# A change to a kernel

A Trainium2 kernel in Tile. Each change is traced through the code before it is run; then its result is given, and at the end why.

## The inputs

From the reference program:

~~~python
D_MODEL = 1024
BATCH = 1
SEQ = 2048
DEPTH = 1
N_MIXERS = 3
HEAD_DIM = 64
N_HEADS = D_MODEL // HEAD_DIM
REL_BUCKETS = 32
REL_MAX_DIST = 2048
Q_BLOCK = 128
LN_EPS = 1e-5
GLA_HEADS = 4
GLA_DK = D_MODEL // 2 // GLA_HEADS
GLA_DV = D_MODEL // GLA_HEADS
GLA_GATE_RANK = 16
GLA_TAU = 16.0
GLA_CHUNK = 64
GLA_IN = 2 * GLA_HEADS * GLA_DK + 2 * GLA_HEADS * GLA_DV + GLA_GATE_RANK
NSA_KV_GROUPS = 4
NSA_Q_PER_KV = N_HEADS // NSA_KV_GROUPS
CMP_LEN = 32
CMP_STRIDE = 16
CMP_HIDDEN = 256
SEL_LEN = 64
SEL_TOP = 16
WIN_LEN = 512
NSA_IN = N_HEADS * HEAD_DIM + 6 * NSA_KV_GROUPS * HEAD_DIM + 3 * N_HEADS
DIL_GROUPS = ((128, 1), (512, 4), (2048, 16))
DIL_IN = len(DIL_GROUPS) * 3 * N_HEADS * HEAD_DIM
D_FF = 2816
CONV_W = 3
DN_ALPHA = (2 * DEPTH) ** 0.25
DN_BETA = (8 * DEPTH) ** -0.25
kernel_name = "hybrid_gla_nsa_dilated_deepnorm"
_drawn_inputs = setup_inputs
def setup_inputs(seed: int = 0) -> dict:
    key = jax.random.key(seed)
    keys = iter(jax.random.split(key, 32))
    def nrm(shape, std):
        return std * jax.random.normal(next(keys), shape, jnp.float32)
    n_a, n_b, n_c = (len(range(m, DEPTH, N_MIXERS)) for m in range(N_MIXERS))
    D = D_MODEL
    hd = N_HEADS * HEAD_DIM
    return {
        'x': nrm((BATCH, SEQ, D), 1.0),
        'c': nrm((BATCH, D), 1.0),
        'rel_table': nrm((REL_BUCKETS, N_HEADS), 0.5),
        'mod_w': nrm((DEPTH, 2, D, 3 * D), 0.5 * D ** -0.5),
        'mod_b': nrm((DEPTH, 2, 3 * D), 0.02),
        'ln_g': 1.0 + nrm((DEPTH, 2, D), 0.02),
        'ln_b': nrm((DEPTH, 2, D), 0.02),
        'gla_w_in': nrm((n_a, D, GLA_IN), D ** -0.5),
        'gla_w_a2': nrm((n_a, GLA_GATE_RANK, GLA_HEADS * GLA_DK), GLA_GATE_RANK ** -0.5),
        'gla_b_a': nrm((n_a, GLA_HEADS * GLA_DK), 0.1),
        'gla_norm_g': 1.0 + nrm((n_a, GLA_DV), 0.02),
        'gla_w_o': nrm((n_a, GLA_HEADS * GLA_DV, D), DN_BETA * (GLA_HEADS * GLA_DV) ** -0.5),
        'nsa_w_in': nrm((n_b, D, NSA_IN), D ** -0.5),
        'nsa_cmp_pe': nrm((n_b, 2, CMP_LEN, HEAD_DIM), 0.1),
        'nsa_cmp_w1': nrm((n_b, 2, CMP_LEN * HEAD_DIM, CMP_HIDDEN), (CMP_LEN * HEAD_DIM) ** -0.5),
        'nsa_cmp_b1': nrm((n_b, 2, CMP_HIDDEN), 0.02),
        'nsa_cmp_w2': nrm((n_b, 2, CMP_HIDDEN, HEAD_DIM), CMP_HIDDEN ** -0.5),
        'nsa_w_o': nrm((n_b, hd, D), DN_BETA * hd ** -0.5),
        'dil_w_in': nrm((n_c, D, DIL_IN), D ** -0.5),
        'dil_w_o': nrm((n_c, hd, D), DN_BETA * hd ** -0.5),
        'ffn_w_up': nrm((DEPTH, D, 2 * D_FF), D ** -0.5),
        'ffn_conv_w': nrm((DEPTH, CONV_W, D_FF), CONV_W ** -0.5),
        'ffn_conv_b': nrm((DEPTH, D_FF), 0.02),
        'ffn_w_down': nrm((DEPTH, D_FF, D), DN_BETA * D_FF ** -0.5),
    }
def setup_inputs(seed=0):
    import zlib
    import numpy as np
    out = dict(_drawn_inputs(seed))
    spreads = {}
    factors = {'gla_b_a': 3.161, 'gla_norm_g': 21.464, 'ffn_conv_b': 8.0}
    for name, (base, spread) in spreads.items():
        noise = np.random.default_rng([zlib.crc32(name.encode()), seed]).standard_normal(out[name].shape)
        drawn = base * np.exp(spread * noise) if base else spread * noise
        out[name] = __import__('jax').numpy.asarray(drawn.astype(out[name].dtype))
    for name, factor in factors.items():
        out[name] = (out[name] * factor).astype(out[name].dtype)
    return out
~~~

## The kernel

This version passes the check below. Parts that the changes do not touch are left out, as marked.

~~~python
from contextlib import ExitStack
import concourse.bass as bass
import concourse.tile as tile
from concourse import mybir
from concourse.masks import make_identity
from concourse._compat import with_exitstack
F32 = mybir.dt.float32
F32R = mybir.dt.float32r
U32 = mybir.dt.uint32
AF = mybir.ActivationFunctionType
ALU = mybir.AluOpType
PSUM = bass.MemoryType.PSUM
DRAM = bass.MemoryType.DRAM
P = 128
D = 1024
S = 2048
KT = D // P
NH = 4
DV = 256
TB = 512
NTB = S // TB
# ... lines 22 to 56 left out
):
    nc = tc.nc
    load = nc.sync.dma_start
    store = nc.sync.dma_start
    const = ctx.enter_context(tc.tile_pool(name="const", bufs=1))
    smp = ctx.enter_context(tc.tile_pool(name="smp", bufs=6))
    rawp = ctx.enter_context(tc.tile_pool(name="rawp", bufs=4))
    hlp = ctx.enter_context(tc.tile_pool(name="hlp", bufs=4))
    t2p = ctx.enter_context(tc.tile_pool(name="t2p", bufs=5))
    zp = ctx.enter_context(tc.tile_pool(name="zp", bufs=4))
    ps = ctx.enter_context(tc.tile_pool(name="ps", bufs=1, space=PSUM))
    dram = ctx.enter_context(tc.tile_pool(name="dram", bufs=1, space=DRAM))
# ... lines 69 to 74 left out
    def psum(tag, bufs=1):
        return ps.tile([P, 512], F32, tag=tag, name="ps_" + tag, bufs=bufs)
    def raw_tile(name="raw"):
        return rawp.tile([P, 1024], F32, tag="raw", name=name)
# ... lines 79 to 89 left out
    def split(h, l, src, lsrc=None):
        accs["copy"] = nc.scalar.copy(h, src)
        if "last" in accs:
            order(accs["copy"], accs["last"])
        return nc.vector.tensor_tensor(l, src if lsrc is None else lsrc, h.bitcast(F32), op=ALU.subtract)
    def mm3(po, a, b, first, last, resumed=False):
        nc.tensor.matmul(po, a[0], b[0], start=first, stop=False, skip_group_check=resumed)
        nc.tensor.matmul(po, a[0], b[1], start=False, stop=False, skip_group_check=resumed)
        return nc.tensor.matmul(po, a[1], b[0], start=False, stop=last, skip_group_check=resumed)
    stream = []
# ... lines 100 to 106 left out
    def load_unit():
        src = stream[len(stream_loads)][0]
        raw = src() if callable(src) else raw_tile()
        stream_loads.append(None if callable(src) else load(raw, src))
        loaded.append(raw)
    def issue(n):
        while len(issued) < min(n, len(stream), stop[0]):
            src, keep_in, kept, gate = stream[len(issued)]
# ... lines 115 to 121 left out
            raw = loaded.pop(0)
            hl = hl_tile()
            if gate is not None:
                rv = raw.rearrange("p (k c) -> p k c", k=2)
                nc.vector.tensor_tensor(rv, rv, gate()[:, None, :].to_broadcast([P, 2, 512]), op=ALU.mult)
            accs["hl"] = split(hl[:, 0], hl[:, 1], raw)
# ... lines 128 to 168 left out
    zn_d = [dram.tile([P, D], F32, name=f"zn_d{i}") for i in range(S // P)]
    hc_d = [[dram.tile([P, NP, 512], F32, name=f"hc_d{h}_{i}") for i in range(7)] for h in range(2)]
# ... lines 171 to 173 left out
    xt_d = [[[dram.tile([P, 1024], F32, name=f"xt_d{h}_{i}_{r}") for r in range(2)] for i in range(7)] for h in range(2)]
    wq_d = [dram.tile([P, 2, 1024], F32, name=f"wq_d{n}") for n in range(16)]
    wvc_d = [[dram.tile([P, 1024], F32, name=f"wvc_d{i}_{q}") for q in range(2)] for i in range(7)]
    waw_d = dram.tile([P, 1024], F32, name="waw_d")
    a3_d = [dram.tile([96, TB], F32, name=f"a3_d{t}") for t in range(NTB)]
    xm1_d = [[dram.tile([P, 1024], F32, name=f"xm1_d{t}_{r}") for r in range(4)] for t in range(NTB)]
    xt1_d = [[dram.tile([P, 1024], F32, name=f"xt1_d{i}_{r}") for r in range(2)] for i in range(7)]
    v_d = [[[dram.tile([P, 1024], F32, name=f"v_d{t}_{s}_{c}") for c in range(2)] for s in range(4)] for t in range(NTB)]
    r_d = [[dram.tile([P, 1024], F32, name=f"r_d{t}_{h}") for h in range(NH)] for t in range(NTB)]
    qk_d = [[dram.tile([P, 1024], F32, name=f"qk_d{t}_{h}") for h in range(NH)] for t in range(NTB)]
    e_d = [[dram.tile([P, 1024], F32, name=f"e_d{t}_{h}") for h in range(NH)] for t in range(NTB)]
    g_d = [[dram.tile([P, 1024], F32, name=f"g_d{t}_{h}") for h in range(NH)] for t in range(NTB)]
    xm2_d = [[dram.tile([P, 2, TB], F32, name=f"xm2_d{t}_{k}") for k in range(4)] for t in range(NTB)]
    G2_d = dram.tile([P, D], F32, name="G2_d")
    def mod_load(t, s, pr, q):
        src = mws[s, 2 * pr:2 * pr + 2, q // 2, :, q % 2 * 512:q % 2 * 512 + 512]
        load(t.rearrange("p (k c) -> p k c", k=2), src.rearrange("k p c -> p k c"))
    def mod_row(raws, dk):
        return raws[dk // 2].rearrange("p (k d c) -> p k d c", k=2, d=2)[:, :, dk % 2]
    def mod_row1(s, pr, raws, after):
        accs[s, pr] = t2p.tile([P, 2, 256], F32, tag="t2", name="macc")
        order(nc.scalar.activation(accs[s, pr], mod_row(raws, 0), AF.Copy, scale=cs[:, 0:1]), after)
    def mod_acc(s):
        return t2p.tile([P, 2, 256], F32, tag="t2", name="macc")
    def mod_cols(s, pr, qs, raws=None, rows=range(KT), seq=None, after=None):
        if raws is None or s == 1:
            raws = {} if raws is None else raws
            for q in qs:
                raws[q] = raw_tile("mraw")
                mod_load(raws[q], s, pr, q)
        for dk in rows:
# ... lines 205 to 208 left out
            if dk == 0:
                accs[s, pr] = mod_acc(s)
                i = nc.vector.tensor_scalar(accs[s, pr], wk, sc, None, op0=ALU.mult)
            else:
                acc = accs[s, pr]
                i = nc.vector.scalar_tensor_tensor(acc, wk, sc, acc, op0=ALU.mult, op1=ALU.add)
# ... lines 215 to 220 left out
    def mod_fin(s, pr, pm=None):
        acc = accs.pop((s, pr))
# ... lines 223 to 225 left out
        for c in range(4):
            mm = nc.tensor.matmul(pm[:, c:c + 1], acc[:, c // 2, c % 2 * P:c % 2 * P + P], one,
# ... lines 228 to 230 left out
    def gate_step(s, dk, gs):
        if dk == 0:
            gs["acc"] = gp.tile([P, D], F32, tag="G", name="G")
        acc = gs["acc"]
        raw = z_tile("graw") if s == 0 else raw_tile("graw")
        load(raw, mwg[s, dk])
        if dk == 0:
            nc.vector.tensor_scalar(acc, raw, cs[:, 0:1], None, op0=ALU.mult)
        else:
            nc.vector.scalar_tensor_tensor(acc, raw, cs[:, dk:dk + 1], acc, op0=ALU.mult, op1=ALU.add)
    def gate_end(s, gs):
        mb = raw_tile("graw")
        load(mb, mbg[s:s + 1].partition_broadcast(P))
        for hf in range(2):
            pm = psum("w", 4)
            sl = slice(hf * 512, hf * 512 + 512)
            nc.tensor.matmul(pm, ones, gs["acc"][:, sl], start=True, stop=True)
            nc.vector.scalar_tensor_tensor(gs["acc"][:, sl], pm, 1.0, mb[:, sl], op0=ALU.add, op1=ALU.add)
    X_AT = ((0, 0), (1, 0), (1, 1), (0, 1))
    def x_raw(hf, n, pr, r):
        half, b = X_AT[n]
        load(r, xm2_d[2 * hf + b][2 * half + pr].rearrange("p k t -> p (k t)"))
    def x_pre(hf, pr):
        b11, b21, b22, b12 = [(raw_tile if hf == 0 else z_tile)("xp") for _ in range(4)]
        for n, r in ((0, b11), (3, b12), (2, b22), (1, b21)):
            x_raw(hf, n, pr, r)
        sub = lambda o, a, b: nc.vector.tensor_tensor(o, a, b, op=ALU.subtract)
        sub(b11, b12, b11)
        store(xt_d[hf][4][pr], b11)
        sub(b12, b22, b12)
        store(xt_d[hf][6][pr], b12)
        sub(b22, b22, b11)
        store(xt_d[hf][5][pr], b22)
        sub(b21, b21, b22)
        store(xt_d[hf][3][pr], b21)
    PROD = (0, 1, 5, 4, 6, 3, 2)
    def u_tile(up, name="U"):
        return up.tile([P, 1032], F32, tag="U", name=name, bufs=2)
    def x_stage(up, hf, i):
        raws = []
        for pr in range(2):
            if hf == 0 and i in PROD[:4]:
                r = u_tile(up, "xs")[:, 0:1024]
            else:
                r = z_tile("xs")
            if i < 3:
                x_raw(hf, i, pr, r)
            else:
                load(r, xt_d[hf][i][pr])
            raws.append(r)
        return raws
    def x_tile(pool, i):
        tag = "xa" if i in PROD[:4] else "xb"
        return pool.tile([P, 2, 1024], F32R, tag=tag, name="xc", bufs=8 if tag == "xa" else 6)
    def x_fill(pool, X, i, raws, tiles=()):
        X[i] = []
        for pr in range(2):
            t = tiles[pr] if tiles else x_tile(pool, i)
            split(t[:, 0], t[:, 1], raws[pr])
            for k in range(2):
                X[i].append((t[:, 0, k * 512:k * 512 + 512], t[:, 1, k * 512:k * 512 + 512]))
    def add(eng, o, a, b, op=ALU.add):
        return eng.tensor_tensor(o, a, b, op=op)
    SUB = ALU.subtract
    lo, hi = slice(0, 512), slice(512, 1024)
    def w_load(hf, j):
        wu, wg = raw_tile("wu"), raw_tile("wg")
# ... lines 298 to 300 left out
    def w_sums1(W):
        if W["hf"] == 0:
            W["s3"] = t2p.tile([P, 512], F32, tag="t2", name="s3")
            add(nc.vector, W["s3"], W["wu"][:, lo], W["wg"][:, lo], SUB)
        add(nc.vector, W["wg"][:, lo], W["wg"][:, lo], W["wg"][:, hi])
    def w_h0(W):
        W["h0"] = hl_tile("h0")
        split(W["h0"][:, 0], W["h0"][:, 1], W["wu"])
    def w_sums2(W):
        if W["hf"] == 0:
            add(nc.vector, W["wu"][:, lo], W["wg"][:, lo], W["wu"][:, lo], SUB)
            add(nc.vector, W["wu"][:, hi], W["wu"][:, hi], W["wu"][:, lo], SUB)
    def w_h2(W):
        W["h2"] = hl_tile("h2")
        if W["hf"] == 0:
            split(W["h2"][:, 0], W["h2"][:, 1], W["wu"])
# ... lines 317 to 322 left out
    def at_unit(u, fn, *a):
        steps.setdefault(u, []).append((fn, a))
    def tick():
        u = pos[0]
        pos[0] += 1
        for fn, a in steps.pop(u, []):
            fn(*a)
    h3_pool = [None]
    def w_h3(W):
        W["h3"] = h3_pool[0].tile([P, 2, 512], F32R, tag="h3", name="h3")
        if W["hf"] == 0:
            split(W["h3"][:, 0], W["h3"][:, 1], W["s3"])
# ... lines 335 to 338 left out
    def w_h1(W):
        W["h1"] = hl_tile("h1")
        split(W["h1"][:, 0], W["h1"][:, 1], W["wg"])
# ... lines 342 to 347 left out
    def mmk(po, w, x, first):
        n = len(w)
        for k in range(n):
            mm = mm3(po, w[k], x[k], first and k == 0, k == n - 1, not first)
        return mm
    def keep(po, name):
        t = t2p.tile([P, 512], F32, tag="t2", name=name)
        return t, nc.scalar.copy(t, po)
    pad = ctx.enter_context(tc.tile_pool(name="pad", bufs=1, side="right"))
    eps = pad.tile([P, 56], F32, name="eps")
    gp = ctx.enter_context(tc.tile_pool(name="gp", bufs=1, side="right"))
    if True:
# ... lines 360 to 364 left out
        def xp_tile(i):
            return x_tile(xap if i in PROD[:4] else xbp, i)
# ... lines 367 to 375 left out
        for n in range(8):
            stream.append((wab[n], None, None, None))
        RAW = {0: 0, 1: 2, 3: 6}
        vraw = {}
        for hf in range(2):
            for i in PROD:
                for u in range(2):
                    src = wab[8 + RAW[i] + u] if i in RAW else wvc_d[i][u]
                    if hf == 0 and i in (0, 1, 5, 4):
                        src = lambda u=u, k={0: 0, 1: 1, 5: 0, 4: 3}[i]: vraw[u][k]
                    stream.append((src, None, None, None))
        V0, R0, V1, R1, B0 = 0, 14, 34, 48, 68
# ... lines 388 to 401 left out
        war = t2p.tile([P, KT, 16], F32, tag="t2", name="war")
# ... lines 403 to 405 left out
        def spin(n, pm, after=None):
            for _ in range(n):
# ... lines 408 to 412 left out
        def at_decays(u, tb, heads):
            at_unit(u - 2, a3_load, tb)
            at_unit(u, decays, tb, heads)
# ... lines 416 to 449 left out
        def make_w2s():
            w2r = t2p.tile([96, 512], F32, tag="t2", name="w2r")
# ... lines 452 to 457 left out
        def mod2():
            nc.vector.tensor_tensor(A2, lnc[:, 0], md[:, 1, :, 1], op=ALU.mult)
            nc.vector.tensor_tensor(B2, lnc[:, 1], md[:, 1, :, 1], op=ALU.mult)
# ... lines 461 to 463 left out
        def a3_load(tb):
            a3[tb] = t2p.tile([P, TB], F32R, tag="t2", name="A3")[0:96]
            load(a3[tb].bitcast(F32), a3_d[tb])
        def decays(tb, heads):
# ... lines 468 to 472 left out
            A3 = a3.pop(tb)
            for h in heads:
# ... lines 475 to 477 left out
                az = t2p.tile([P, TB], F32, tag="t2", name="az")
                mn = t2p.tile([P, TB], F32, tag="t2", name="mn")
# ... lines 480 to 487 left out
                nc.vector.tensor_tensor_scan(az, smask, mn, 0.0, op0=ALU.mult, op1=ALU.add)
# ... lines 489 to 498 left out
        def mm_a(pa, w, xs, kts):
            for kt in kts:
                for n, xm in enumerate(xs[kt]):
                    end = kt == KT - 1 and n == len(xs[kt]) - 1
                    nc.tensor.matmul(pa[0:96], w[:, kt], xm[0], start=kt == 0 and n == 0, stop=False)
                    nc.tensor.matmul(pa[0:96], w[:, kt], xm[1], start=False, stop=end)
        def evac_a(pa, tb):
            A3 = t2p.tile([96, TB], F32R, tag="t2", name="A3")
# ... lines 507 to 512 left out
        def gate_rows(tb, X):
            w = accs.pop("waw")
            if tb == 2:
                xs = [[X[0][k]] for k in range(4)] + [[X[1][k]] for k in range(4)]
            else:
                xs = [[X[0][k], X[4][k]] for k in range(4)] + [[X[2][k]] for k in range(4)]
            pa = psum("w", 4)
            mm_a(pa, w, xs, range(KT))
            evac_a(pa, tb)
        def x_put(X, i, pr, raw, t=None):
# ... lines 523 to 526 left out
            split(t[:, 0], t[:, 1], raw)
# ... lines 528 to 544 left out
        def gemm_f(xm, tag):
            w = unit()
            wv = w.rearrange("p s (k c) -> p s k c", k=KT)
            po = psum(tag, 4)
            for kt in range(KT):
                mm3(po, (wv[:, 0, kt], wv[:, 1, kt]), xm[kt], kt == 0, kt == KT - 1)
            return po
        def qk_out(tb, h, pq, pk):
            t = raw_tile("qk")
# ... lines 554 to 556 left out
        X = [None] * 7
        x1 = []
        def gemm_start():
            banks = [psum("mm", 4) for _ in range(4)]
# ... lines 561 to 564 left out
            def make(pr):
# ... lines 566 to 573 left out
                for k in range(2):
# ... lines 575 to 579 left out
                    if kt == 0:
                        rr = t2p.tile([P, 512], F32, tag="t2", name="xr")
                        seq(nc.vector.tensor_scalar(rr, r, a, b, op0=ALU.mult, op1=ALU.add))
# ... lines 583 to 608 left out
            for pr in range(4):
# ... lines 610 to 627 left out
                views = [(po, w.rearrange("p s (k c) -> p s k c", k=KT)) for po, w in ((pq, fw[0]), (pk, fw[1]))]
                def part(kt, a, b):
                    for po, wv in views:
                        nc.tensor.matmul(po, wv[:, a, kt], xm[kt][b], start=kt + a + b == 0,
# ... lines 632 to 656 left out
            po = gemm_f(xm, "w")
# ... lines 658 to 666 left out
            qk_out(0, 3, po, pk)
            t_first(0)
        def v_raw(q):
            two = [xbp.tile([P, 2, 1024], F32, tag="xb", name="vraw", bufs=6) for _ in range(2)]
            vraw[q] = [t[:, k] for t in two for k in range(2)]
            for n, r in enumerate(vraw[q]):
                load(r, wab[8 + 2 * n + q])
        def v_sums(q):
            r11, r12, r21, r22 = vraw[q]
            add(nc.vector, r22, r21, r22)
            add(nc.vector, r21, r11, r21, SUB)
            issue(8 + q + 1)
            add(nc.vector, r11, r22, r11, SUB)
        def v_sums2(q):
            r11, r12, r21, r22 = vraw[q]
            add(nc.vector, r12, r12, r11, SUB)
# ... lines 683 to 686 left out
        def t_first(pr):
            b11, b21, b12, b22 = tok(pr)
            add(nc.vector, b11, b12, b11, SUB)
            x_put(X, 4, pr, b11)
            add(nc.vector, b11, b22, b11, SUB)
            x_put(X, 5, pr, b11)
        def t_6(pr):
            b11, b21, b12, b22 = tok(pr)
            add(nc.vector, b12, b22, b12, SUB)
            x_put(X, 6, pr, b12)
        def t_3(pr):
            b11, b21, b12, b22 = tok(pr)
            add(nc.vector, b21, b21, b11, SUB)
            x_put(X, 3, pr, b21)
        def t_2(pr):
            x_put(X, 2, pr, tok(pr)[3])
        def v_out(tb, t, c, src):
            if (tb, c) == (0, 0):
                vt = rawp.tile([P, 2, 2, DV], F32R, tag="raw", name="vt")
            else:
                vt = zp.tile([P, 2, 2, DV], F32R, tag="z", name="vt")
            s2 = src.rearrange("p (n c) -> p n c", n=2)
            split(vt[:, :, 0], vt[:, :, 1], s2)
            store(v_d[tb][t][c], vt.bitcast(F32).rearrange("p n s c -> p (n s c)"))
        def v_group(hf, X):
            A = [psum("mm", 4) for _ in range(4)]
            C = p1 = u2 = u3 = None
            def ev_half(name):
                two = [ev_tile(name) for _ in range(2)]
                return [two[t // 2][:, t % 2 * 512:t % 2 * 512 + 512] for t in range(4)]
            for i in PROD:
                if i in (1, 4):
                    C = [psum("w", 4) for _ in range(4)]
# ... lines 720 to 733 left out
                if i == 0:
                    p1 = [t2p.tile([P, 512], F32, tag="t2", name="p1") for _ in range(4)]
# ... lines 736 to 755 left out
        def r_load(hf, h):
            W = dict(hf=0, half=hf, j=h, d2=None, d3=None, wu=raw_tile("wu"), wg=raw_tile("wg"))
# ... lines 758 to 763 left out
        def r_up(p, after=None):
# ... lines 765 to 778 left out
        def r_end(p, after=None):
# ... lines 780 to 786 left out
        def x_stage1(i):
            raws = []
            for pr in range(2):
                r = z_tile("xs")
# ... lines 791 to 795 left out
        def done_x(p, i):
            if p["refill"] is not None:
                for pr, r in enumerate(staged.pop(0)):
                    x_put(p["refill"], i, pr, r)
                if nexts:
                    x_stage1(nexts.pop(0))
        def r_iter(W, Wn, prev, X, refill):
            p = dict(W=W, X=X, refill=refill)
            def prod(i, po, first):
                mmk(po, w_parts(W, i), X[i], first)
# ... lines 806 to 808 left out
            p1, _ = keep(pa, "p1")
# ... lines 810 to 854 left out
        def r_group(hf, X, XN, then=None):
            W, prev = rw["W"], None
            w_h3(W)
            for h in range(NH):
                Wn = r_load(hf, h + 1) if h + 1 < NH else None
                if h + 1 == NH and XN is not None:
                    nexts.extend(PROD)
                    for _ in range(2):
                        x_stage1(nexts.pop(0))
# ... lines 864 to 870 left out
        def x_prep(pr):
            b11, b12, b21, b22 = [z_tile("xp") for _ in range(4)]
            for r, tb, p in ((b11, 2, pr), (b12, 3, pr), (b22, 3, pr + 2), (b21, 2, pr + 2)):
                load(r, xT[tb, p])
                modulate(r, p)
                store(xm1_d[tb][p], r)
            sub = lambda o, a, b: nc.vector.tensor_tensor(o, a, b, op=ALU.subtract)
            sub(b11, b12, b11)
            store(xt1_d[4][pr], b11)
            sub(b12, b22, b12)
            store(xt1_d[6][pr], b12)
            sub(b22, b22, b11)
            store(xt1_d[5][pr], b22)
            sub(b21, b21, b22)
            store(xt1_d[3][pr], b21)
        gs1 = {}
        def mods(q):
            if q >= 8 and q % 4 not in held[q // 4]:
                held[q // 4][q % 4] = z_tile("mraw")
# ... lines 890 to 895 stand in the diff
        stop[0] = NS["v0"]
        gemm_start()
        for k, f, pr in ((0, t_first, 1), (1, v_sums2, 0), (2, t_6, 0), (3, t_6, 1), (4, v_sums2, 1), (5, t_3, 0), (6, t_3, 1),
                         (8, t_2, 0), (9, t_2, 1)):
            at_unit(V0 + k, f, pr)
        at_unit(V0 + 8, r_first, 0)
        at_unit(V0 + 11, r_first1)
        at_unit(V0 + 12, r_first2)
        at_unit(V0 + 11, waw_load)
        at_unit(R0, gate_rows, 1, X)
        for u, heads in ((4, (0,)), (9, (1,)), (14, (2, 3))):
            at_decays(R0 + u, 0, heads)
            at_decays(R1 + u, 1, heads)
        at_unit(R0 + 3, x_prep, 0)
        at_unit(R0 + 8, x_prep, 1)
        XN1 = [None] * 7
        held = [{} for pr in range(4)]
# ... lines 913 to 915 left out
        for n in range(16):
            u = V1 + 2 + n if n < 8 else R1 + n - 5
            at_unit(u, mods, n)
            if n % 4 == 3:
                at_unit(R1 + 2 if n < 8 else u + 2, mod_fin, 1, n // 4)
        at_unit(R1 + 14, mod2)
        at_unit(V1 + 9, r_first, 1)
        at_unit(V1 + 11, r_first1)
        at_unit(V1 + 12, r_first2)
        at_unit(V1 + 11, waw_load)
        at_unit(R1, gate_rows, 2, XN1)
        at_unit(R1 + 4, waw_load)
        at_unit(R1 + 6, gate_rows, 3, XN1)
        for k in range(8):
            at_unit(R1 + 6 + k, gate_step, 0, k, gs1)
        at_unit(R1 + 17, gate_end, 0, gs1)
        for pr in range(4):
            at_unit(R1 + 16, get_early, pr)
        v_group(0, X)
        stop[0] = NS["v0"]
        at_unit(R0 + 14, lambda: (load_unit(), load_unit()))
        at_unit(R0 + 16, lambda: (stop.__setitem__(0, NS["v1"]), issue(NS["v0"] + 1)))
        at_unit(R0 + 18, lambda: issue(NS["v0"] + 2))
        r_group(0, X, XN1)
        v_group(1, XN1)
        for _ in range(2):
            for n in range(8):
                stream.append((wab[16 + n], None, None, None))
        for n in range(8):
# ... lines 945 to 953 stand in the diff
        operand = {}
        pools = {}
        def xg_tile():
            return pools["act"].tile([P, 2, 1024], F32R, tag="xg", name="xg", bufs=5)
        def get(key, pr):
            kind, tb = key
            t = xg_tile()
            r = early.pop((key, pr), None)
            if r is None:
                r = raw_tile("xraw")
                load(r, xm1_d[tb][pr] if kind == "Q" else g_d[tb][pr])
            split(t[:, 0], t[:, 1], r)
            xs = operand.setdefault(key, [])
            for k in range(2):
                xs.append((t[:, 0, k * 512:k * 512 + 512], t[:, 1, k * 512:k * 512 + 512]))
        def open_act():
            xax.close()
            pools["act"] = actx.enter_context(tc.tile_pool(name="actp", bufs=1, reuse_waits="tile"))
# ... lines 972 to 974 left out
        assert pos[0] == B0, pos
        evx.close()
        ab = abx.enter_context(tc.tile_pool(name="ab", bufs=1, side="right", reuse_waits="tile"))
        actp = pools["act"]
# ... lines 979 to 981 left out
        S32 = ab.tile([P, NH, DV], F32, name="S32")
        Shl = [None] * NH
        def head_l(H):
# ... lines 985 to 990 left out
        def head_s(H):
            if H["tb"] >= 2:
                H["E"] = edir.pop((H["tb"], H["h"]))
            E, qk = H["E"], H["qk"]
            el = H["el"] = smp.tile([P, 3, 4], F32, tag="el", name="el", bufs=6)
            ev = E[:, 0].rearrange("p (s c t) -> p s c t", s=4, c=2)
            nc.gpsimd.tensor_copy(el[:, 0], ev[:, :, 0, CH - 1])
            nc.gpsimd.tensor_copy(el[:, 2], ev[:, :, 1, CH - 1])
            nc.gpsimd.tensor_tensor(el[:, 1], el[:, 0], el[:, 2], op=ALU.mult)
            Q32 = ab.tile([P, 4, 192], F32, tag="Q32", name="Q32")
            qv = qk[:, 0].rearrange("p (s c t) -> p s c t", s=4, c=2)
            nc.vector.scalar_tensor_tensor(Q32[:, :, 0:64], qv[:, :, 0], QSCALE, ev[:, :, 0], op0=ALU.mult, op1=ALU.mult)
            nc.vector.scalar_tensor_tensor(Q32[:, :, 128:192], qv[:, :, 1], QSCALE, ev[:, :, 1], op0=ALU.mult, op1=ALU.mult)
            nc.vector.tensor_tensor(Q32[:, :, 64:128], Q32[:, :, 128:192],
                                    el[:, 0, :, None].to_broadcast([P, 4, 64]), op=ALU.mult)
            Q = ab.tile([P, 2, 4, 192], F32R, tag="Q", name="Q", bufs=2)
            split(Q[:, 0], Q[:, 1], Q32)
            H["Q"] = Q
            KI32 = t2p.tile([P, TB], F32, tag="t2", name="KI32")
            nc.vector.tensor_tensor(KI32, qk[:, 1], E[:, 1], op=ALU.mult)
            KI = zp.tile([P, 2, 512], F32R, tag="z", name="KI")
            split(KI[:, 0], KI[:, 1], KI32)
            kk = KI32.rearrange("p (s c t) -> p s c t", s=4, c=2)
            d = el[:, 1:3].rearrange("p c s -> p s c")[:, :, :, None].to_broadcast([P, 4, 2, CH])
            nc.vector.tensor_tensor(kk, kk, d, op=ALU.mult)
            H["KI"], H["KK"] = KI, KI32
        def head_v(H):
            H["v"] = []
            for s in range(4):
                v = ab.tile([P, 2, DV], F32R, tag="v", name="v", bufs=7)
                load(v.bitcast(F32), v_d[H["tb"]][s][H["h"] // 2].rearrange("p (n s c) -> p n s c", n=2, s=2)[:, H["h"] % 2])
                H["v"].append(v)
        def head_r(H):
            H["sr"] = ab.tile([P, 2, 512], F32, tag="sr", name="sr", bufs=2)
            load(H["sr"], r_d[H["tb"]][H["h"]].rearrange("p (s c) -> p s c", s=2))
        def head_a(H):
# ... lines 1027 to 1030 left out
            split(KTt[:, 0], KTt[:, 1], pt)
# ... lines 1032 to 1034 left out
            for g in range(2):
# ... lines 1036 to 1045 left out
                at = ab.tile([P, 2, 2, P], F32R, tag="at", name="at", bufs=4)
                split(at[:, 0], at[:, 1], am)
                H["at"].append(at)
        def head_b(H):
            h, v, KTt, el = H["h"], H["v"], H["KT"], H["el"]
            H["S"] = []
            for g in range(2):
                pst = psum("w", 4)
                for i in range(2):
                    s = 2 * g + i
                    H["S"].append(Shl[h])
                    if H["last"] and s == 3:
                        continue
                    tk = slice(s * P, s * P + P)
                    po = pst[:, i * DV:i * DV + DV]
                    mm3(po, (KTt[:, 0, tk], KTt[:, 1, tk]), (v[s][:, 0], v[s][:, 1]), True, True)
                for i in range(2):
                    s = 2 * g + i
                    if H["last"] and s == 3:
                        continue
                    po = pst[:, i * DV:i * DV + DV]
                    if H["S"][s] is None:
                        nc.vector.tensor_copy(S32[:, h], po)
                    else:
                        nc.vector.scalar_tensor_tensor(S32[:, h], S32[:, h], el[:, 1, s:s + 1], po,
                                                       op0=ALU.mult, op1=ALU.add)
                    st1 = ab.tile([P, 2, DV], F32R, tag="Shl", name="Shl", bufs=8)
                    split(st1[:, 0], st1[:, 1], S32[:, h])
                    Shl[h] = st1
                    if i == 0:
                        H["S"][-1] = st1
        def head_c(H):
            h, v, Q = H["h"], H["v"], H["Q"]
            on = zp.tile([P, 4, DV], F32, tag="z", name="on")
            ss = smp.tile([P, 4], F32, tag="ss", name="ss")
            for g in range(2):
                po = psum("w", 4)
                at = H["at"][g]
                for i in range(2):
                    s = 2 * g + i
                    pos_ = po[:, i * DV:i * DV + DV]
                    st = H["S"][s]
                    mm3(pos_, (at[:, 0, i], at[:, 1, i]), (v[s][:, 0], v[s][:, 1]), True, st is None)
                    if st is not None:
                        mm3(pos_, (Q[:, 0, s, 0:128], Q[:, 1, s, 0:128]), (st[:, 0], st[:, 1]), False, True)
                nc.scalar.copy(on[:, 2 * g:2 * g + 2].rearrange("p s c -> p (s c)"), po)
            sq = t2p.tile([P, DV], F32, tag="t2", name="sq")
            for s in range(4):
                nc.scalar.activation(sq, on[:, s], AF.Square, scale=1.0 / 16.0, accum_out=ss[:, s:s + 1])
            rsqrt_eps(ss, ss)
            for s in range(4):
                nc.scalar.activation(on[:, s], on[:, s], AF.Copy, scale=ss[:, s:s + 1])
            H["on"] = on
        def head_d(H):
            on, sr = H["on"], H["sr"]
            for e in range(2):
                pt = psum("w", 4)
# ... lines 1103 to 1109 stand in the diff
                bn = nc.vector.bn_stats(st[:, i], z[:, i * 512:i * 512 + 512])
                if after is not None:
                    order(bn, after)
            mv = smp.tile([P, 2], F32, tag="mv", name="mv")
            nc.vector.bn_aggr(mv, st)
            rs = smp.tile([P, 2], F32, tag="rs", name="rs")
            rsqrt_eps(rs[:, 0:1], mv[:, 1:2])
            nc.gpsimd.tensor_scalar(rs[:, 1:2], mv[:, 0:1], rs[:, 0:1], -1.0, op0=ALU.mult, op1=ALU.mult)
            nc.scalar.activation(z, z, AF.Identity, bias=rs[:, 1:2], scale=rs[:, 0:1])
        def ln1(tb, t, zs, after=None):
            normalise(zs[t], after)
            store(zn_d[tb * 4 + t], zs[t])
        def ln1_out(tb, zs, prs, by_act=False):
            for pr in prs:
                if zs is None:
# ... lines 1125 to 1127 left out
                for k in range(2):
                    kt = 2 * pr + k
                    pt = psum("w", 4)
                    for t in range(4):
                        src = z[:, t * 256 + k * P:t * 256 + k * P + P] if zs is None else zs[t][:, kt * P:kt * P + P]
                        nc.tensor.transpose(pt[:, t * P:t * P + P], src, ident)
                    xt = t2p.tile([P, TB], F32, tag="t2", name="xt")
                    if by_act:
                        nc.scalar.activation(xt, pt, AF.Identity, bias=B2[:, kt:kt + 1], scale=A2[:, kt:kt + 1])
                    else:
                        nc.vector.tensor_scalar(xt, pt, A2[:, kt:kt + 1], B2[:, kt:kt + 1], op0=ALU.mult, op1=ALU.add)
                    store(xm2_d[tb][pr][:, k], xt)
        zs_of = {}
        def load_z(tb):
            zs = zs_of[tb] = []
            for t in range(4):
                z = z_tile() if tb == NTB - 1 else actp.tile([P, D], F32, tag="zs", name="zs", bufs=4)
                load(z, xrow[tb * 4 + t])
                zs.append(z)
        def q_segment(tb):
            key = "Q", tb
            for ps_ in range(2):
                banks = [psum("mm", 4) for _ in range(4)]
# ... lines 1151 to 1157 left out
        def o_segment(tb):
            gated, zs = operand["O", tb], zs_of[tb]
            for half in range(2):
                cs_ = slice(half * 512, half * 512 + 512)
                banks = [psum("mm", 4) for _ in range(4)]
# ... lines 1163 to 1166 left out
                        tk = slice(t * P, t * P + P)
                        for k in range(2):
                            kt = 2 * u + k
                            mm3(banks[t], (gated[kt][0][:, tk], gated[kt][1][:, tk]), (wv[:, 0, k], wv[:, 1, k]),
                                kt == 0, kt == KT - 1)
                    if u < 3:
                        tick()
                for t in range(4):
                    nc.vector.scalar_tensor_tensor(zs[t][:, cs_], zs[t][:, cs_], ALPHA, banks[t], op0=ALU.mult, op1=ALU.add)
                    if half == 1 and tb < NTB - 1:
                        ln1(tb, t, zs)
                tick()
                if half == 0 and tb == NTB - 1:
                    part_end()
        first = {}
        def first_w():
            first["W"] = w_load(0, 0)
# ... lines 1184 to 1189 stand in the diff
            late_up["up"] = ctx.enter_context(tc.tile_pool(name="up", bufs=1, side="right", reuse_waits="tile"))
            late_up["X0"] = [None] * 7
            for i in PROD[:4]:
                tiles = [x_tile(late_up["up"], i) for pr in range(2)]
                x_fill(late_up["up"], late_up["X0"], i, x_stage(late_up["up"], 0, i), tiles)
        head = []
        for m in range(16):
            H = dict(tb=m // 4, h=m % 4, last=m // 4 == NTB - 1)
            head.append(H)
# ... lines 1199 to 1205 stand in the diff
            for pr in range(4):
                if n > 0:
                    at_unit(B0 + 8 * n - 4 + pr + {2: 1, 6: 2}.get(n, 0) * (pr == 3), get, key, pr)
            if key[0] == "O":
                at_unit(B0 + 8 * n - 1, load_z, key[1])
# ... lines 1211 to 1218 stand in the diff
        for kind, tb in SEG:
            (q_segment if kind == "Q" else o_segment)(tb)
        assert not steps, steps
        zs_last = zs_of[NTB - 1]
        up, X0, XN = late_up["up"], late_up["X0"], [None] * 7
        actx.close()
    ur = ctx.enter_context(tc.tile_pool(name="ur", bufs=1, reuse_waits="tile"))
    if True:
        h3_pool[0] = ur
        def prod(st, i, po, first):
            mm = mmk(po, w_parts(st["W"], i), st["X"][i], first)
            if st["refill"] is not None:
                x_fill(up if i in PROD[:4] else ur, st["refill"], i, ahead_x.pop(0))
                if len(nextx) > 0:
                    ahead_x.append(x_stage(up, 1, nextx.pop(0)))
            return mm
        def hid_tile(name):
            return ur.tile([P, 512], F32, tag="hid", name=name, bufs=6)
# ... lines 1237 to 1241 left out
        def conv_b(ct, U, b, j):
            o = 512 * b
            for i in (1, 0):
                nc.vector.scalar_tensor_tensor(ct, U[:, o + i:o + i + 512], cw_sb[:, j, i:i + 1], ct,
                                               op0=ALU.mult, op1=ALU.add)
# ... lines 1247 to 1250 left out
        held = []
        def hid_out(hf, j, h0, h1):
# ... lines 1253 to 1258 left out
            a11, a21 = held.pop()
# ... lines 1260 to 1262 left out
            add(nc.vector, a11, a11, a21, SUB)
# ... lines 1264 to 1268 left out
        def hid_late():
            if late:
                o, m, a11, a12, a22 = late.pop()
                add(nc.vector, a22, a22, a11, SUB)
                store(o[5][:, m], a22)
                add(nc.vector, a12, a12, a22, SUB)
                store(o[2][:, m], a12)
        wd = []
        def down_fold(m, G2):
# ... lines 1278 to 1281 left out
            for r in wd:
                add(nc.vector, r, r, G2, ALU.mult)
        def down_sums(m):
# ... lines 1285 to 1289 left out
            t3 = t2p.tile([P, 512], F32, tag="t2", name="wt3")
            add(nc.vector, t3, rb[:, hi], ra[:, hi], SUB)
            store(wc_d[6][:, m], t3)
            add(nc.vector, ra[:, hi], ra[:, hi], ra[:, lo], SUB)
            store(wc_d[4][:, m], ra[:, hi])
            add(nc.vector, ra[:, lo], rb[:, hi], ra[:, hi], SUB)
            store(wc_d[5][:, m], ra[:, lo])
            add(nc.vector, rb[:, lo], rb[:, lo], ra[:, lo], SUB)
            store(wc_d[3][:, m], rb[:, lo])
        def prev_gate(p):
            prod(p, 3, p["pa"], False)
            add(nc.vector, p["h0"], p["h0"], p["pa"], ALU.mult)
# ... lines 1302 to 1305 left out
                nc.gpsimd.tensor_copy(halo[:, p["j"]], p["U"][:, 1024:1026])
            p["h1"] = conv_a(p["U"], 1, p["j"])
        def prev_end(p, after):
            silu(p["h1"], after)
            add(nc.vector, p["h1"], p["h1"], p["g1"], ALU.mult)
            hid_out(p["hf"], p["j"], p["h0"], p["h1"])
        W = first["W"]
        def x_halves(i):
            X0[i] = []
            for pr in range(2):
                t = x_tile(ur, i)
                half, b = X_AT[i] if i < 4 else (0, 0)
                for k in range(2):
                    r = hid_tile("xs")
                    load(r, xm2_d[b][2 * half + pr][:, k] if i < 3 else xt_d[0][i][pr][:, k * 512:k * 512 + 512])
                    h = t[:, :, k * 512:k * 512 + 512]
                    accs["crit"] = split(h[:, 0], h[:, 1], r)
                    X0[i].append((h[:, 0], h[:, 1]))
        x_halves(6)
        w_h3(W)
        gs2 = {}
        nextx, ahead_x = list(PROD), []
        todo = {3 + pr: [(ln1_out, NTB - 1, None, (pr,), True)] for pr in range(4)}
        todo |= {9: [(x_pre, 1, 0)], 12: [(x_pre, 1, 1)]}
        prev = None
        for n in range(2 * NJ):
            hf, j = divmod(n, NJ)
            Wn = w_load((n + 1) // NJ, (n + 1) % NJ) if n + 1 < 2 * NJ else None
            if n == NJ - 2:
                for _ in range(2):
                    ahead_x.append(x_stage(up, 1, nextx.pop(0)))
            st = dict(j=j, hf=hf, W=W, X=X0 if hf == 0 else XN, refill=XN if n == NJ - 1 else None)
            pa = st["pa"] = psum("mm", 4)
            prod(st, 0, pa, True)
            p1, _ = keep(pa, "p1")
            if hf == 1 and j % 2 == 1:
                down_fold(j // 2, G2)
            if Wn is not None:
# ... lines 1344 to 1349 left out
            U = st["U"] = u_tile(up)
# ... lines 1351 to 1361 left out
            if n == 0:
                accs["last"] = u2i
                x_fill(ur, X0, 3, first["x"])
# ... lines 1365 to 1387 left out
            if n == 0:
                x_halves(2)
            if 13 <= n < 21:
                gate_step(1, n - 13, gs2)
            if n == 21:
                gate_end(1, gs2)
                G2 = gs2["acc"]
            if n < 2:
                for t in (2 * n, 2 * n + 1):
                    ln1(NTB - 1, t, zs_last, accs["crit"] if n == 0 else st["g1i"])
            for f, *a in todo.pop(n, ()):
# ... lines 1399 to 1407 left out
    def row(i):
        if i < 2:
            r = gp.tile([P, D], F32, tag="G", name="row0") if i == 0 else ur.tile([P, D], F32, tag="h3", name="row1")
            load(r, lnrow[i:i + 1].partition_broadcast(P))
            nc.vector.tensor_scalar(r, r, ALPHA, None, op0=ALU.mult)
            return r
        hs = []
        for half in range(2):
            hs.append(ur.tile([P, 512], F32, tag="hid", name=f"row{i}", bufs=6))
# ... lines 1417 to 1421 left out
    def d_load():
# ... lines 1423 to 1425 left out
        for d in (hc_d[p][i], wc_d[i]):
            flip[0] += 1
            r = raw_tile() if flip[0] % 2 else z_tile("draw")
# ... lines 1429 to 1431 left out
    def d_split():
        n, raws = dloaded[len(dready)]
        got = []
        for k, r in enumerate(raws):
            if len(dready) % 3 == 2 and len(dready) > 2:
                use = hl_tile()
            else:
                use = up.tile([P, 2, 1024], F32R, tag="xa", name="dhl", bufs=8)
            split(use[:, 0, 0:n * 512], use[:, 1, 0:n * 512], r[:, 0:n * 512])
# ... lines 1441 to 1448 left out
    acc, acct = {}, {}
    def init_acc(p, b, t):
        if t % 2 == 0:
            acct[p, b, t // 2] = ur.tile([P, 2, D], F32, tag="xb", name="acc", bufs=6)
        a = acct[p, b, t // 2][:, t % 2]
        load(a, zn_d[p * 8 + b * 4 + t])
        nc.vector.tensor_tensor(a, a, rows[0], op=ALU.mult)
        nc.vector.tensor_tensor(a, a, rows[1], op=ALU.add)
        acc[p, b, t] = a, smp.tile([P, 4], F32, tag="lsm", name="lsm", bufs=15)
    def ln2_last(p, b, t):
        a, sm = acc.pop((p, b, t))
        st = sts.pop()
# ... lines 1461 to 1466 left out
        for half in range(2):
            cs_ = slice(half * 512, half * 512 + 512)
            y = t2p.tile([P, 512], F32, tag="t2", name="y")
            i = nc.vector.scalar_tensor_tensor(y, a[:, cs_], mv[:, 0:1], rows[2][half], op0=ALU.subtract, op1=ALU.mult)
# ... lines 1471 to 1473 left out
            for c0, c1 in zip(cut, cut[1:]):
                nc.vector.scalar_tensor_tensor(y[:, c0:c1], y[:, c0:c1], rs[:, 0:1], rows[3][half][:, c0:c1],
                                               op0=ALU.mult, op1=ALU.add)
                store(outr[p * 8 + b * 4 + t][:, half * 512 + c0:half * 512 + c1], y[:, c0:c1])
    sts = []
    def ln2(p, b, t):
        a, sm = acc.pop((p, b, t))
        nc.gpsimd.tensor_tensor(sm[:, 2:3], sm[:, 0:1], sm[:, 1:2], op=ALU.add)
        nc.gpsimd.tensor_scalar(sm[:, 2:3], sm[:, 2:3], -1.0 / D, None, op0=ALU.mult)
        sq = u_tile(up, "sq")
        nc.scalar.activation(sq[:, 0:1024], a, AF.Square, bias=sm[:, 2:3], accum_out=sm[:, 3:4])
        ys = []
        for half in range(2):
            cs_ = slice(half * 512, half * 512 + 512)
            y = t2p.tile([P, 512], F32, tag="t2", name="y")
            nc.vector.scalar_tensor_tensor(y, a[:, cs_], sm[:, 2:3], rows[2][half], op0=ALU.add, op1=ALU.mult)
            ys.append(y)
        nc.gpsimd.tensor_scalar(sm[:, 3:4], sm[:, 3:4], 1.0 / D, EPS, op0=ALU.mult, op1=ALU.add)
        nc.gpsimd.tensor_tensor(sm[:, 3:4], sm[:, 3:4], mhalf[:, 0:1], op=ALU.pow)
        for half in range(2):
            cs_ = slice(half * 512, half * 512 + 512)
            nc.vector.scalar_tensor_tensor(ys[half], ys[half], sm[:, 3:4], rows[3][half], op0=ALU.mult, op1=ALU.add)
# ... lines 1496 to 1504 left out
    for p in range(2):
        bank = {"A": [None] * 4, "C": [None] * 4}
        for i in ORDER:
# ... lines 1508 to 1520 left out
            def evict(t):
                a, sm = acc[p, b, t]
                acc_out = {"accum_out": sm[:, half:half + 1]} if whole and not outer else {}
                nc.vector.scalar_tensor_tensor(a[:, cs_], bank[kind][t], 1.0, a[:, cs_],
                                               op0=ALU.mult, op1=ALU.add, **acc_out)
# ... lines 1526 to 1533 left out
            if outer:
                nc.vector.memset(eps, EPS)
                got = [d_get(q + gi) for gi in range(ng)]
                for t in range(4):
                    sts.append(smp.tile([P, 2, 6], F32, tag="bst", name="bst"))
                    nc.vector.bn_stats(sts[-1][:, 0], acc[p, b, t][0][:, 0:512])
                    for gi in range(ng):
                        mms(t, gi, got[gi])
                        if gi % 3 == 1 and work:
                            f, *a_ = work.pop(0)
                            f(*a_)
                    evict(t)
            else:
                for gi in range(ng):
                    got = d_get(q + gi)
                    if work and (gi > 0 or work[0][0] is init_acc):
                        f, *a_ = work.pop(0)
# ... lines 1551 to 1557 left out
def _layout(i):
# ... lines 1559 to 1564 left out
    colblk = lambda w: w.reshape(KT, P, P).transpose(1, 0, 2).reshape(P, D)
    pairs = lambda w: [w[u * 256:u * 256 + 256].reshape(2, P, 512).transpose(1, 0, 2).reshape(P, D) for u in range(4)]
# ... lines 1567 to 1583 left out
    xT = x.T.reshape(4, 2, P, NTB, TB).transpose(3, 0, 2, 1, 4).reshape(NTB, 4, P, 1024)
    ms = mw[:, :, 0:2048].reshape(2, 2, 4, P, 2, KT, P).transpose(0, 5, 1, 3, 2, 4, 6).reshape(2, KT, 2, P, 1024)
    return dict(
        x=x, xT=xT, cT=f(i["c"]).reshape(KT, P).T,
        mws=ms, mwg=mw[:, :, 2048:].reshape(2, KT, P, D),
# ... lines 1589 to 1591 left out
        wab=np.stack(units), wr=np.stack(rs), wa=win[:, 3072:3088].reshape(KT, P, 16).transpose(1, 0, 2),
# ... lines 1593 to 1595 left out
        wdn=f(i["ffn_w_down"])[0].reshape(NJ, P, D),
    )
def kernel(**inputs):
# ... lines 1599 to 1609 left out
    args.append(nc.dram_tensor("out_0_dram", (S, D), _mybir.dt.float32, kind="ExternalOutput").ap())
# ... lines 1611 to 1613 left out
    return r.results[0]["out_0_dram"].reshape(1, S, D)
~~~

## The check

Each version is built for the chip and then run in the instruction-level simulator with its race detector on. The run must end, and the outputs must be finite and agree with the reference within bounds. A version can fail by a data race, a semaphore race, a deadlock, NaN or inf, wrong values, a read of memory that it has not written, or a refusal by the build. The simulator fills memory that was never written with NaN and refuses most reads of bytes that still belong to an earlier tile. Tile gives a tile its slot at its first write; tiles of one tag take their slots in the order in which the code first writes them, while other ready work may be reordered; a deadlock over slots is found when the kernel is built.

## Change 1, to the kernel above

~~~diff
--- before.py
+++ after.py
@@ -890,6 +890,7 @@
                 mod_load(held[q // 4][q % 4], 1, q // 4, q % 4)
             mod_cols(1, q // 4, (q % 4,), held[q // 4])
         early = {}
+        DIRECT = (0, NTB - 1)
         def get_early(pr):
             r = early[("Q", 1), pr] = z_tile("xraw")
             load(r, xm1_d[1][pr])
@@ -945,9 +946,11 @@
             stream.append((wab[24 + n], wq_d[8 + n], None, lambda n=n: gs1["acc"][:, (n // 4) * 512:(n // 4) * 512 + 512]))
         for n in range(8):
             stream.append((wab[16 + n], None, None, None))
-        for _ in range(3):
+        for _ in range(2):
             for n in range(8):
                 stream.append((None, None, wq_d[8 + n], None))
+        for n in range(8):
+            stream.append((wab[24 + n], None, None, lambda n=n: gs1["acc"][:, (n // 4) * 512:(n // 4) * 512 + 512]))
         at_unit(R1 + 14, lambda: (load_unit(), load_unit()))
         at_unit(R1 + 16, lambda: (stop.__setitem__(0, 1 << 30), issue(NS["v1"] + 1)))
         at_unit(R1 + 18, lambda: issue(NS["v1"] + 2))
@@ -1103,7 +1106,10 @@
                 for s in range(4):
                     nc.tensor.transpose(pt[:, s * P:s * P + P], on[:, s, e * P:e * P + P], ident)
                 nc.vector.scalar_tensor_tensor(sr[:, e], pt, ng_sb[:, e:e + 1], sr[:, e], op0=ALU.mult, op1=ALU.mult)
-            store(g_d[H["tb"]][H["h"]].rearrange("p (s c) -> p s c", s=2), sr)
+            if H["tb"] in DIRECT:
+                early[("O", H["tb"]), H["h"]] = sr.rearrange("p s c -> p (s c)")
+            else:
+                store(g_d[H["tb"]][H["h"]].rearrange("p (s c) -> p s c", s=2), sr)
         def normalise(z, after=None):
             st = smp.tile([P, 2, 6], F32, tag="bst", name="bst")
             for i in range(2):
@@ -1184,6 +1190,21 @@
             first["x"] = [raw_tile("xs") for pr in range(2)]
             for pr in range(2):
                 load(first["x"][pr], xt_d[0][3][pr])
+        xps = {}
+        def xp_load(pr):
+            xps[pr] = [raw_tile("xp") for _ in range(4)]
+            for n, r in zip((0, 3, 2, 1), xps[pr]):
+                x_raw(0, n, pr, r)
+        def xp_sums(pr):
+            b11, b12, b22, b21 = xps.pop(pr)
+            add(nc.vector, b11, b12, b11, SUB)
+            store(xt_d[0][4][pr], b11)
+            add(nc.vector, b12, b22, b12, SUB)
+            store(xt_d[0][6][pr], b12)
+            add(nc.vector, b22, b22, b11, SUB)
+            store(xt_d[0][5][pr], b22)
+            add(nc.vector, b21, b21, b22, SUB)
+            store(xt_d[0][3][pr], b21)
         late_up = {}
         def part_end():
             abx.close()
@@ -1199,7 +1220,7 @@
             u = B0 + 1 + (11 * m) // 4
             if m >= 8:
                 at_decays(u - 1, m // 4, (m % 4,))
-            for k, f in ((-1, head_l), (0, head_s), (2, head_a), (2, head_v), (3, head_b), (4, head_r), (5, head_c), (7, head_d)):
+            for k, f in ((-1, head_l), (0, head_s), (2, head_a), (2, head_v), (3, head_b), (6 if m in (2, 14) else 4, head_r), (5, head_c), (7, head_d)):
                 at_unit(u + k, f, H)
         SEG = (("Q", 1), ("Q", 2), ("O", 0), ("Q", 3), ("O", 1), ("O", 2), ("O", 3))
         for n, key in enumerate(SEG):
@@ -1211,8 +1232,9 @@
         for tb, u in ((0, 24), (1, 40), (2, 48)):
             at_unit(B0 + u + 1, lambda tb: ln1_out(tb, zs_of[tb], range(0, 2)), tb)
             at_unit(B0 + u + 2, lambda tb: ln1_out(tb, zs_of[tb], range(2, 4)), tb)
-        at_unit(B0 + 45, x_pre, 0, 0)
-        at_unit(B0 + 47, x_pre, 0, 1)
+        for u, pr in ((43, 0), (46, 1)):
+            at_unit(B0 + u, xp_load, pr)
+            at_unit(B0 + u + 1, xp_sums, pr)
         at_unit(B0 + 49, first_w)
         at_unit(B0 + 53, lambda: (w_sums1(first["W"]), w_h0(first["W"])))
         at_unit(B0 + 54, lambda: (w_sums2(first["W"]), w_h2(first["W"])))
~~~

### Trace

1. The hunks, in order.
 - `DIRECT = (0, NTB - 1)`, a tuple (0, 3).
 - The last eight stream entries change from `(None, None, wq_d[8 + n], None)` to `(wab[24 + n], None, None, gate)`. They now touch tag "raw" (4 slots), tag G and the hl tiles.
 - `head_d` for tb 0 and 3 leaves `sr` (tag "sr", 2 slots) in `early` in place of the store to `g_d`.
 - `xp_load` and `xp_sums` are new: four raw tiles per pr, stores into `xt_d[0]`.
 - `head_r` moves from offset 4 to 6 for m = 2 and 14.
 - `x_pre` at units 45 and 47 becomes `xp_load`/`xp_sums` at 43/44 and 46/47.

2. Does `early` deliver the right bytes? `head_d` writes key `(("O", tb), h)`, and `get` pops `(key, pr)` with key `("O", tb)`, so h meets pr. `sr` is [P, 2, 512] contiguous, and its flat view has the layout that the `g_d` store used. `split` reads it on ScalarE and VectorE from SBUF, which is legal. For tb 1 and 2 the pop returns None and `g_d` is loaded after its store. The `g_d` tiles of tb 0 and 3 have no reader left. The bytes are right.

3. Does each `get` follow its `head_d`? Units relative to B0, with u = 1 + 11m//4. For m = 0..3, u = 1, 3, 6, 9 and `head_d` = 8, 10, 13, 16. The O0 gets (n = 2) are at 12, 13, 14, 16. For m = 12..15, u = 34, 36, 39, 42 and `head_d` = 41, 43, 46, 49. The O3 gets (n = 6) are at 44, 45, 46, 49. At the ties 16, 46 and 49 the head loop has registered first, so the entry exists. Order closed.

4. Can two "sr" slots hold these lifetimes? `head_r` for m = 0..5 is at 5, 7, 12, 13, 16, 18. At 12, m = 2 needs the slot of m = 0, whose reader `get` is also at 12 but later in the list. At 13, m = 3 stands likewise before the get of m = 1. Those gets need only sr(0), sr(1) and an xg slot, not the waiting load, so they can run while it waits. For m = 4 at 16 the get of m = 2 was at 14, and m = 5 at 18 follows the get at 16. At the end, m = 14 loads at 45 after the get at 44, and m = 15 at 46 after the get at 45. No cycle follows from tag "sr".

5. Is `sr` alive when `abx.close()` runs? `part_end` follows half 0 of O3, whose ticks are 48 to 51. The last get is at 49. Closed.

6. Do `xp_load` and `xp_sums` compute what `x_pre` did? The zip order (0, 3, 2, 1) gives b11, b12, b22, b21, as in the unpacking. The four subtractions and the store targets 4, 6, 5, 3 are the same. They read `xm2_d[0]` and `xm2_d[1]`, written by `ln1_out` at 25, 26, 41 and 42, before 43. `first_w` at 49 reads `xt_d[0][3]`, stored at 44 and 47. Values and order hold.

7. Do the gated entries give the right weights? O0 uses `wab[24 + n]` times the same slice of `gs1["acc"]` and keeps the result in `wq_d[8 + n]`; the new entries repeat that product. `gs1["acc"]` has tag G with one slot. The next writer, `gate_step(1, 0, gs2)`, runs at n = 13 of the FFN, so it waits on reads that come earlier in the code. The values are the same.

8. Which raw slots do the new entries need, and who else holds them? `raw_tile` draws from `rawp`, `bufs=4`. Before the change the O3 units came from `wq_d` with source None, so they had no weight raw to load. Now every O3 unit needs `raw = loaded.pop(0)`, then the gate, then `split(hl[:, 0], hl[:, 1], raw)`. `load_unit` fills the raw; `issue` fills the hl tile.

9. How far ahead do these loads run? The printed transitions call `load_unit()` twice, then `issue(NS + 1)` and `issue(NS + 2)`. That indicates two raws waiting and about two issued units ahead. The lines that set the steady distance and the skip over kept entries are left out. O3 is units 48 to 55, one weight unit each. At tick 49 unit 49 has been taken. If two or three are issued ahead and two more loaded, raws are traced through about 53 or 54. At least raw(55) then falls after tick 49.

10. What does tick 49 place in tag "raw"? `first_w` runs `w_load(0, 0)`, with `wu, wg = raw_tile("wu"), raw_tile("wg")`, then `first["x"] = [raw_tile("xs") for pr in range(2)]`. That is four tiles, all four slots. raw(55) is first written after them, so it needs one of these released.

11. When is one released? `wu` is read by `w_h0` at 53, then rewritten by `w_sums2` and read by `w_h2` at 54. `wg` is read by `w_h1`, which splits into a later hl tile. The two "xs" tiles are read by `x_fill(ur, X0, 3, first["x"])` at n = 0 of the FFN, after products that use W. So no slot frees before the splits into h0 and h2.

12. Can those splits run first? `w_h0` and `w_h2` use `hl_tile`, as the stream does, with four slots in all. The stream's hl(55) is issued ahead of its unit, at about 52 or 53, before h2 at 54. Tiles of one tag are first written in code order, so if hl(55) has h2's tag, h2 waits behind hl(55). hl(55) reads raw(55). raw(55) waits for `wu`, which waits for h2. That would be a circle. If hl(55) were issued later than h2, the four hl slots might let h2 through; the two-ahead distance in the printed lines puts it earlier.

13. Do `xp_load`'s four raws at 43 and 46 make a similar circle? Stream raws traced before them leave through `issue`, which needs hl slots that PE frees without the xp tiles. Those traced after wait on `xp_sums`, which needs only its loads. This closes.

14. Weighing. Values, keys, the two "sr" slots and the xm2/xt ordering hold. The weak place is the last weight segment in raw tiles behind `first_w`'s four long-lived ones: if the lookahead is about four or five units, one or two of the eight raws come after them, and a slot cycle through an hl tag would be found when the kernel is built. The distance itself is in left-out lines, so a longer lookahead would let the version pass. The forecast is a deadlock.

Verdict before the run: it deadlocks (chance of passing: 36 in 100).

### Result

The version deadlocked.

~~~text
DeadlockException: Deadlock detected!
Tile raw_7973 (needed by I-7974, InstDMACopy from kernel.py::110) is waiting for a slot of tag 'raw' (without tag= or offset=, a tile's tag is its name) of pool 'rawp' (bufs=4); all of that tag's slots are held by wg_7966, wu_7965, xs_7969, xs_7970.
Tile U_8623 (needed by I-8624, InstMemset from kernel.py::1374) is waiting for a slot of tag 'U' (without tag= or offset=, a tile's tag is its name) of pool 'up' (bufs=2); all of that tag's slots are held by U_8306, U_8466.
If the tiles on a line above must be live at the same time, raise bufs= for their tag or give some of them another tag.
  line 1633, in kernel: with _tile.TileContext(nc) as tc:
~~~

## Trying a fix

Steps 10 to 12 found this: `raw_7973` is the `load_unit` load at line 110, traced behind `first_w`'s `wu_7965`, `wg_7966`, `xs_7969`, `xs_7970`. `U_8623`, behind `U_8306` and `U_8466`, likely follows. The repair must trace every last weight raw and split before `first_w`.

~~~diff
--- before.py
+++ after.py
@@ -1236,5 +1236,5 @@
             at_unit(B0 + u, xp_load, pr)
             at_unit(B0 + u + 1, xp_sums, pr)
-        at_unit(B0 + 49, first_w)
+        at_unit(B0 + 49, lambda: (issue(len(stream)), first_w()))
         at_unit(B0 + 53, lambda: (w_sums1(first["W"]), w_h0(first["W"])))
         at_unit(B0 + 54, lambda: (w_sums2(first["W"]), w_h2(first["W"])))
~~~

The count given to `issue` is absolute, so all eight gated units stay and the remaining raws and hl tiles are traced before `wu`, `h0` and `h2`. Six hl tiles beyond unit 49 share four slots, but each waits only for matmuls of earlier units, whose operands are already traced by tick 49. The new risk is the left-out body of `issue` and `unit`, or an order there that dislikes the longer lookahead. A pass is likely. Chance of passing: 82 in 100.

The patched version passed the check.

The pass confirms that tracing the remaining weight loads ahead of `first_w` cures the build's deadlock; the patched version was not run on a chip. All eight gated units stay. The patch gives up the short hl lookahead at the end of O3. The try says the repair "must trace every last weight raw and split" first, but the message asks for a raw slot; no run shows that the splits had to move. Lines 115 to 121 of `issue` and the body of `unit` are not printed, so the try rests on a guess at them.

## Why change 1 failed

Tiles of one tag are first written in the order in which the code writes them. That rule is Tile's, and it decides the case: a load traced behind long-lived tiles of its tag cannot go ahead of them. Before the change the last eight units came from `wq_d` without a source, so no weight raw was left to load after tick 49. For a circle, the readers that would free those tiles must in turn wait for that load. That they do so through an hl tile, whose first write comes after the stream's in code order, is inferred.

On a chip. The build stops while the instructions are being ordered, so no program exists and nothing reaches a chip.

The trace in hindsight. Steps 8 to 12 decided it. Steps 9 and 12 rested on left-out lines: the lookahead, and the claim that hl(55) precedes h2. The failing result shows a stream raw load behind the four tiles of `first_w`, and the patched version, which issues the whole stream first, passes. Neither names the hl link or the unit number. Step 13 cleared the raw tiles of `xp_load`; the patched version leaves them as they were and passes, which agrees. The "U" wait was not foreseen; it is gone in the patched version too.

To carry over. When a change adds loads to a tag, list the tiles of that tag that the code writes before each new load, and check that enough of them can be released without anything that itself waits for that load.
